# A change to a kernel

A Trainium2 kernel in raw Bass. Each change is traced through the code before it is run; then its result is given, and at the end why.

## The inputs

From the reference program:

~~~python
D_MODEL = 1024
BATCH = 1
SEQ = 256
DEPTH = 2
GRID_W = 64
CTX_LEN = 256
EPS = 1e-6
A_HEADS = 4
A_HEAD_DIM = 128
A_WIDTH = A_HEADS * A_HEAD_DIM
SHORT_CONV_W = 5
DELTA_CHUNK = 64
B_Q_HEADS = 8
B_KV_HEADS = 2
B_HEAD_DIM = 64
B_GROUP = B_Q_HEADS // B_KV_HEADS
B_WIDTH = B_Q_HEADS * B_HEAD_DIM
B_KV_WIDTH = B_KV_HEADS * B_HEAD_DIM
ROPE_AXIS_PAIRS = B_HEAD_DIM // 4
ROPE_THETA = 10000.0
Q_BLOCK = 128
OFF_Z_A = 3 * A_WIDTH
OFF_BA_A = OFF_Z_A + A_WIDTH
OFF_Q_B = OFF_BA_A + 4 * A_HEADS
OFF_K_B = OFF_Q_B + B_WIDTH
OFF_V_B = OFF_K_B + B_KV_WIDTH
HYB_IN_WIDTH = OFF_V_B + B_KV_WIDTH
MIX_WIDTH = A_WIDTH + B_WIDTH
CONF_WIDTH = D_MODEL
CONF_KERNEL = 31
FFN_HIDDEN = ((8 * D_MODEL + 3 * 256 - 1) // (3 * 256)) * 256
N_EVEN = (DEPTH + 1) // 2
N_ODD = DEPTH // 2
F32 = jnp.float32
DEPTH_2 = 1
CHUNK = 64
S5_WIDTH = 512
S5_GROUP = 16
S5_GROUPS = S5_WIDTH // S5_GROUP
S5_STATE = 64
CONV_WIDTH = 512
CONV_K = 3
ATTN_HEADS = 8
HEAD_DIM = 64
N_BRANCH = 3
def setup_inputs(seed=0):
    out = dict(first_inputs(seed))
    for name, value in second_inputs(seed + 1).items():
        if name != "x":
            out[name + "_2"] = value
    return out
def setup_inputs(seed=0):
    import zlib
    import numpy as np
    out = dict(_drawn_inputs(seed))
    spreads = {}
    factors = {'hyb_out_norm': 9.218,
     'hyb_q_norm': 8.0,
     'hyb_k_norm': 8.0,
     'conf_b_in': 6.629,
     'conf_dw_b': 4.382,
     'conf_ln_b': 7.177,
     'conf_b_out': 4.943,
     'b_gate_2': 8.0,
     's5_a_re_2': 64.0,
     's5_a_im_2': 34.496,
     's5_log_dt_2': 37.712,
     's5_b_re_2': 46.912,
     's5_b_im_2': 48.6,
     's5_c_re_2': 48.84,
     's5_c_im_2': 48.08}
    for name, (base, spread) in spreads.items():
        noise = np.random.default_rng([zlib.crc32(name.encode()), seed]).standard_normal(out[name].shape)
        drawn = base * np.exp(spread * noise) if base else spread * noise
        out[name] = __import__('jax').numpy.asarray(drawn.astype(out[name].dtype))
    for name, factor in factors.items():
        out[name] = (out[name] * factor).astype(out[name].dtype)
    return out
~~~

## The kernel

This version passes the check below. Parts that the changes do not touch are left out, as marked.

~~~python
from contextlib import ExitStack
import numpy as np
import concourse.bass as bass
from concourse import mybir
F32 = mybir.dt.float32
F32R = mybir.dt.float32r
BF16 = mybir.dt.bfloat16
ALU = mybir.AluOpType
ACT = mybir.ActivationFunctionType
AXX = mybir.AxisListType.X
P = 128
D = 1024
T = 256
KT = D // P
TT = T // P
EPS = 1e-6
# ... lines 17 to 30 left out
LEVELS = 7
# ... lines 32 to 37 left out
MOD_C = 384
# ... lines 39 to 50 left out
SLOT = 3072
# ... lines 52 to 57 left out
FIRST = {_name: CHUNK[_name, 0] for _name, _, _ in STREAM}
# ... lines 59 to 71 left out
    at, out = 0, {}
# ... lines 73 to 106 left out
        self.engine, self.sem, self.n = engine, sem, 0
    def mark(self, ins):
        self.n += 1
        ins.then_inc(self.sem, 1)
    def sync(self):
        self.engine.wait_ge(self.sem, self.n)
# ... lines 113 to 121 left out
    def turn(self, n, banks=(0, 1, 2, 3)):
        return [self.take(banks[i % len(banks)]) for i in range(n)]
BANKS = Banks()
USE = {}
def take_y(name):
    before = BANKS.n[4:7]
    USE[name] = BANKS.take(7), before
# ... lines 129 to 161 left out
USE["mod1"].append(BANKS.take(4))
# ... lines 163 to 170 stand in the diff
USE["conf_i"] = BANKS.turn(8)
USE["conv31"] = BANKS.turn(3, (2, 3))
# ... lines 173 to 180 stand in the diff
USE["in_a"] = BANKS.turn(12)
# ... lines 182 to 196 left out
USE["fa_o"] = BANKS.turn(AH // 2, (6,))
# ... lines 198 to 205 stand in the diff
DONE = []
# ... lines 207 to 239 left out
def build(nc, w, w_mod1, cols_in, rows_in, consts_in, b_out_in, c_bd_in, glu_in, b_in, x_in, ctx_in, out):
    ctx = ExitStack()
    with ctx:
        def sb(name, n, dt=F32):
            return ctx.enter_context(nc.sbuf_tensor(name, [P, n], dt))
# ... lines 245 to 248 left out
        def sem(name):
            return ctx.enter_context(nc.semaphore(name))
# ... lines 251 to 264 left out
        ybuf_t = sb("ybuf", TT * D)
        nrm_t = sb("nrm", TT * D)
        ybuf, nrm = view(ybuf_t, 0, TT, D), view(nrm_t, 0, TT, D)
        aT_t, aT_r = sb_both("aT", KT * 2 * T)
        aT = view(aT_t, 0, KT, 2 * T)
# ... lines 270 to 272 left out
        rowbc = sb("rowbc", D)
# ... lines 274 to 278 left out
        yT_t = sb("yT", KT * T)
        yT = view(yT_t, 0, KT, T)
        x_hi, x_lo = view(aT_r, 0, KT, T), view(aT_r, KT * T, KT, T)
        w_hi = [arena_r[:, at:at + SLOT] for at in (7168, 1024)]
        w_lo = [arena_r[:, at:at + SLOT] for at in (10240, 4096)]
# ... lines 284 to 288 left out
        ngain = view(sb("ngain", 7 * KT), 0, 7, KT)
        nshift = view(sb("nshift", 7 * KT), 0, 7, KT)
# ... lines 291 to 293 left out
        psum = ctx.enter_context(nc.psum_tensor("psum", [P, 8 * 512], F32))
        def bank(use):
            b = use[0] if isinstance(use, tuple) else use
            return psum[:, 512 * b:512 * b + 512]
        Y = psum[:, 2048:4096].rearrange("p (t n) -> p t n", t=TT)
        def slot(c):
            s = c % SLOTS
            return ring[:, s * SLOT:(s + 1) * SLOT]
# ... lines 302 to 312 left out
        ident, ones = const("ident"), const("ones")
# ... lines 314 to 318 left out
        def stat(n):
# ... lines 320 to 327 stand in the diff
        ptok = view(tok_t, 0, TT, HYB_T - 512)
# ... lines 329 to 341 left out
        X = view(arena, 0, 8, 512)
        XT = view(arena, 4096, 8, 512)
# ... lines 344 to 348 left out
        S = view(aT_t, 3072, 2, 512)
# ... lines 350 to 380 left out
        ring_used = sem("ring_used")
        bank_full = [sem(f"bank_full{b}") for b in range(8)]
        bank_free = [sem(f"bank_free{b}") for b in range(8)]
        x_loaded, ctx_loaded = sem("x_loaded"), sem("ctx_loaded")
# ... lines 385 to 390 left out
        cond_ready = sem("cond_ready")
# ... lines 392 to 399 stand in the diff
        split_ready = sem("split_ready")
        block_used = sem("block_used")
        x_rounded, x_split = sem("x_rounded"), sem("x_split")
        h_step = sem("h_step")
        act_on = sem("act_on")
        stored = sem("stored")
        act_c, dve_c, pool_c = sem("act_chain"), sem("dve_chain"), sem("pool_chain")
# ... lines 407 to 459 left out
        cumq = s5v().rearrange("p (t e) -> p t e", t=2)
# ... lines 461 to 467 stand in the diff
            if use[1]:
                pe.wait_ge(bank_free[use[0]], use[1])
        def wait_full(eng, use):
            eng.wait_ge(bank_full[use[0]], use[1] + 1)
        def wait_read(eng, use):
            eng.wait_ge(bank_free[use[0]], use[1] + 1)
        def filled(ins, use):
            ins.then_inc(bank_full[use[0]], 1)
        def freed(ins, use):
            ins.then_inc(bank_free[use[0]], 1)
        @block.sync
        def _(sp):
            def load(c, name, j, i=0):
                width = w[name].shape[2]
                part = w[name][j, :, :] if isinstance(i, int) else \
                    w[name][bass.ds(j + i, 1), :, :].rearrange("a p n -> p (a n)")
                sp.dma_start(slot(c)[:, 0:width], part).then_inc(ring_ready[c % SLOTS], 16)
# ... lines 485 to 492 left out
            for j in range(NMOD):
# ... lines 494 to 497 left out
                sp.dma_start(slot(j % 2), w_mod1[j, :, :]).then_inc(mod1_loaded[j % 2], 16)
            for name, n, _ in STREAM[3:]:
                c0 = FIRST[name]
                head = min(n, SLOTS)
                for j in range(head):
# ... lines 503 to 507 left out
                    wait_used(c0 + j)
                    load(c0 + j, name, j)
                turns = (n - head) // SLOTS
                if turns > 1:
                    with sp.Fori(0, turns) as i:
                        for s in range(SLOTS):
                            wait_used(c0 + head + s, i)
                            load(c0 + head + s, name, head + s, SLOTS * i)
                    head += turns * SLOTS
                for j in range(head, n):
                    wait_used(c0 + j)
                    load(c0 + j, name, j)
            for t in range(TT):
                sp.wait_ge(h_ready, 10 + t + 1)
# ... lines 522 to 524 left out
        def _(pe):
            mm = nc.tensor.matmul
            def wait_ring(c, i=0):
                pe.wait_ge(ring_ready[c % SLOTS], 16 * (c // SLOTS + 1) + 16 * i)
            def transposes(use, parts):
                wait_free(pe, use)
                for n, part in enumerate(parts):
# ... lines 532 to 542 stand in the diff
            def mod0(j):
# ... lines 544 to 550 left out
                for b in range(3):
                    at = 3584 + 2 * (3 * j + b)
                    if own:
                        for k in range(KT):
                            last = mm(psum[:, at:at + 2], slot(c)[:, k * MOD_C + b * P:k * MOD_C + (b + 1) * P],
                                      cond[:, 2 * k:2 * k + 2], start=(k == 0), stop=(k == KT - 1))
                        continue
                    if j < MOD_CTX:
# ... lines 559 to 566 stand in the diff
            def row_bc(p):
                pe.wait_ge(diag_ready, p + 1)
                for half, use in enumerate(USE["row", p]):
                    wait_free(pe, use)
                    filled(mm(bank(use), ones, diag[:, half * 512:half * 512 + 512], start=True, stop=True), use)
# ... lines 572 to 578 left out
            def out_rows(c0, lhs, p, wait=None, bias=False):
                wait_y(p)
                if bias:
                    for t in range(TT):
# ... lines 583 to 602 stand in the diff
                uses, (parts, before, _) = USE[name], FFNS[name]
# ... lines 604 to 608 left out
                def wait_part(j, part, i):
                    pe.wait_ge(split_ready, before + parts * j + part + 1 + SLOTS * parts * i)
                def block_in(j, i=0):
                    use = uses[j]
                    if isinstance(i, int):
                        wait_free(pe, use)
                    else:
                        pe.wait_ge(bank_free[use[0]], use[1] + i)
                    for part in range(parts - 1):
                        wait_part(j, part, i)
                        into = bank(use)[:, part * T:(part + 1) * T]
                        for k in range(KT):
                            at = part * D + k * P
                            hi, lo = w_hi[j % 2][:, at:at + P], w_lo[j % 2][:, at:at + P]
                            mm(into, hi, x_hi[:, k, :], start=(k == 0), stop=False)
# ... lines 624 to 629 stand in the diff
                    pe.wait_ge(bank_free[use[0]], use[1] + 1 + i)
                    for t in range(TT):
                        hi, lo = (x[:, j % 2, t * P:(t + 1) * P] for x in (h_hi, h_lo))
                        for act_part, w_part in ((hi, w_hi), (hi, w_lo), (lo, w_hi)):
                            for half in range(2):
# ... lines 635 to 648 stand in the diff
                        block_in(j, i)
                        block_out(j - 1, i)
                for j in range(2 + SLOTS * turns, n):
                    block_in(j)
# ... lines 653 to 673 left out
            uses = iter(USE["hyb_t"])
# ... lines 675 to 836 left out
            row_bc(0)
# ... lines 838 to 855 stand in the diff
                wait_read(pe, USE["conf_i"][c])
# ... lines 857 to 865 left out
            for n, src in enumerate((cc, csq)):
# ... lines 867 to 869 left out
                for i, k in enumerate(order):
# ... lines 871 to 874 left out
                    last = mm(bank(use)[:, 0:T], ones, src[:, k, :], start=(i == 0), stop=(i == KT - 1))
                filled(last, use)
# ... lines 877 to 888 stand in the diff
                    c, use = FIRST[name] + b // per, USE[name][b]
# ... lines 890 to 892 left out
                    if name == "in_v":
                        t = b % 2
                        for k in range(KT):
                            last = mm(bank(use)[:, 0:V2C], aT[:, k, t * P:(t + 1) * P],
# ... lines 897 to 903 stand in the diff
                next(filler)
# ... lines 905 to 998 left out
            for j in range(8):
# ... lines 1000 to 1003 left out
                for part in range(2):
                    use = USE["branch"][2 * j + part]
                    wait_free(pe, use)
                    for br in ((0, 1), (2,))[part]:
                        for k in range(4):
                            wat = at + (4 * br + k) * P
                            last = mm(bank(use)[:, (br % 2) * T:(br % 2 + 1) * T], slot(c)[:, wat:wat + P],
                                      ys[br][:, k, :], start=(k == 0), stop=(k == 3))
# ... lines 1012 to 1020 stand in the diff
            fn = nc.scalar.activation
# ... lines 1022 to 1024 left out
            act.dma_start(h, x_in.rearrange("(t p) n -> p t n", p=P)).then_inc(x_loaded, 16)
# ... lines 1026 to 1029 left out
            def norm_stats(i):
                src = ybuf if i == 0 else h
                for t in range(TT):
                    if i == 0:
                        act.wait_ge(ctx_loaded, 16)
                    elif i == 1:
# ... lines 1036 to 1071 stand in the diff
                    if part == 0:
                        act.wait_ge(ring_ready[c % SLOTS], 16 * (c // SLOTS + 1) + 16 * i)
                    if j >= 2 and part == 0:
                        act.wait_ge(bank_full[uses[j - 2][0]], uses[j - 2][1] + 1 + i)
# ... lines 1076 to 1078 left out
                    fn(w_hi[j % 2][:, at], slot(c)[:, at], ACT.Copy).then_inc(split_hi, 1)
            def ffn(name, n, func):
                uses, parts = USE[name], FFNS[name][0]
                def one(j, i=0):
                    if j + 1 < n:
                        split(name, j + 1, range(parts - 1), i)
                    act.wait_ge(bank_full[uses[j][0]], uses[j][1] + 1 + i)
                    if j >= 2:
                        act.wait_ge(bank_free[uses[j - 2][0]], uses[j - 2][1] + 1 + i)
                    fn(sg[:, j % 2, :], bank(uses[j])[:, 0:T], func).then_inc(act_on, 1)
# ... lines 1089 to 1093 left out
                with act.Fori(0, turns) as i:
                    for q in range(SLOTS):
# ... lines 1096 to 1101 stand in the diff
            norm_evac(0)
            norm_evac(1)
            act.wait_ge(margins, 1)
            for b, use in enumerate(USE["hyb_f"]):
# ... lines 1106 to 1108 left out
            uses = iter(USE["hyb_t"])
# ... lines 1110 to 1132 left out
            fn(att_ss, att_ss, ACT.Sqrt).then_inc(att_sd, 1)
# ... lines 1134 to 1182 left out
            fn(g_a, g_a, ACT.Ln, bias=1.0).then_inc(sp_ready, 1)
            for n, use in enumerate(USE["to_feat"]):
                wait_full(act, use)
                dst = kT[:, n // 2, :, (n % 2) * P:(n % 2 + 1) * P] if n < 4 else qT[:, :, (n - 4) * P:(n - 3) * P]
# ... lines 1187 to 1208 left out
            fn(ro_ss, ro_ss, ACT.Sqrt).then_inc(ro_sd, 1)
            for t, use in enumerate(USE["y_t"]):
                wait_full(act, use)
                freed(fn(yT[:, 0:4, t * P:(t + 1) * P], bank(use).rearrange("p (a b) -> p a b", a=NH), ACT.Copy), use)
            row_copy(0)
            split("ffn0", 0, range(3))
            post_stats(0)
# ... lines 1216 to 1222 stand in the diff
            ffn("ffn0", NF, ACT.Silu)
# ... lines 1224 to 1228 left out
            for c in range(8):
# ... lines 1230 to 1233 left out
                fn(csig[:, c % 2, :], bank(use)[:, T:2 * T], ACT.Sigmoid,
                   bias=col("conf_b_in")[:, 8 + c:9 + c]).then_inc(csig_ready, 1)
# ... lines 1236 to 1238 left out
            for k in range(KT):
                act.wait_ge(ln_x, k + 1)
                fn(csq[:, k, :], cc[:, k, :], ACT.Square).then_inc(csq_done, 1)
            wait_read(act, USE["ln"][1])
            fn(crs, crs, ACT.Sqrt).then_inc(ln_sd, 1)
            for k in range(KT):
                act.wait_ge(csq_ready, k + 1)
                fn(cout[:, k, :], csq[:, k, :], ACT.Silu, scale=col("conf_ln_g")[:, k:k + 1],
                   bias=col("conf_ln_b")[:, k:k + 1]).then_inc(conf_out, 1)
# ... lines 1248 to 1252 left out
            fn(sin_h, phi, ACT.Sin, scale=PI).then_inc(s5_trig, 1)
            fn(cos_h, s5_b, ACT.Sin, scale=-PI, bias=halfpi[:, :]).then_inc(s5_trig, 1)
            act.wait_ge(s5_arg, 2)
            fn(trig_tmp[:, 2, :], trig_tmp[:, 0, :], ACT.Sin, scale=PI).then_inc(s5_trig, 1)
            fn(trig_tmp[:, 3, :], trig_tmp[:, 1, :], ACT.Sin, scale=-PI, bias=halfpi[:, :]).then_inc(s5_trig, 1)
            row_copy(2)
            act.wait_ge(bbar_ready, 1)
            split("ffn1", 0, range(3))
# ... lines 1261 to 1267 stand in the diff
            norm_evac(5)
# ... lines 1269 to 1304 left out
            for n in range(NATT + 5):
                if n < NATT:
# ... lines 1307 to 1312 left out
                    fn(fa_p[:, n % 3, 0:width], fa_p[:, n % 3, 0:width], ACT.Exp, bias=fa_max[:, n:n + 1],
                       accum_out=fa_sum[:, n:n + 1]).then_inc(fa_exp, 1)
# ... lines 1315 to 1336 left out
            row_copy(4)
            act.wait_ge(merged, 8)
            split("ff", 0, range(2))
# ... lines 1340 to 1346 stand in the diff
        def _(dve):
            v = nc.vector
            tt, ts, stt = v.tensor_tensor, v.tensor_scalar, v.scalar_tensor_tensor
            ch = Chain(dve, dve_c)
            def mod(layer, vectors):
                if layer == 0:
                    dve.wait_ge(ring_used, len(MOD0_PE))
                    src = psum[:, 3584:3680].rearrange("p (n c) -> p n c", c=2)
# ... lines 1355 to 1393 left out
            def mod_steps(layer, j):
# ... lines 1395 to 1412 left out
                for k in range(KT):
                    if k:
                        dve.wait_ge(mac, mac_n[0])
                    for n, (dst, which, width) in enumerate(todo):
                        part = chunk[:, k * MOD_C:(k + 1) * MOD_C]
# ... lines 1418 to 1428 left out
            mac_n = [0]
# ... lines 1430 to 1485 stand in the diff
                    dve.wait_ge(split_hi, before + parts * j + part + 1 + SLOTS * parts * i)
                    at = slice(part * D, part * D + D)
                    tt(w_lo[j % 2][:, at], slot(c)[:, at], w_hi[j % 2][:, at].bitcast(F32), ALU.subtract).then_inc(split_ready, 1)
            def ffn(name, n, base, second):
                uses, (parts, _, used) = USE[name], FFNS[name]
                def one(j, i=0):
# ... lines 1492 to 1494 left out
                    if j:
                        dve.wait_ge(bank_free[uses[j - 1][0]], uses[j - 1][1] + 1 + i)
                    step = 2 * (base + j) + 2 * SLOTS * i
                    tt(h_tmp, sg[:, j % 2, :], bank(uses[j])[:, second:second + T], ALU.mult).then_inc(h_step, 1)
# ... lines 1499 to 1517 left out
            first = [j for j in range(MOD_CTX) if j not in MOD0_PE]
# ... lines 1519 to 1524 stand in the diff
            mod(0, (0, 1))
# ... lines 1526 to 1549 left out
            mean_eps(att_ss, att_ss, AHD).then_inc(att_ms, 1)
            dve.wait_ge(att_sd, 1)
            v.reciprocal(att_r, att_ss).then_inc(att_rs, 1)
# ... lines 1553 to 1555 left out
            def att_scale(n):
                wait_read(dve, USE["att_s"][n])
                ch(v.reciprocal(att_inv[:, n:n + 1], att_sum[:, n:n + 1]))
                ts(att_p[:, n % 3, :], att_p[:, n % 3, :], att_inv[:, n:n + 1], None, ALU.mult).then_inc(att_norm, 1)
# ... lines 1560 to 1629 left out
            for s in range(4):
# ... lines 1631 to 1660 left out
                for d in range(2):
                    st = ORDER[d][s]
                    if s >= 2:
                        use = USE["os", s, d]
                        wait_full(dve, use)
                        dst = o_sum[:, st, :] if s == 2 else tmp_st[:, d, :]
# ... lines 1667 to 1676 left out
            mean_eps(ro_ss, ro_ss, HD).then_inc(ro_ms, 1)
# ... lines 1678 to 1680 left out
            for t in range(TT):
                ch(tt(quad(ymix[:, t, :]), quad(o_sum[:, t, :]), bc_in(ro_r[:, 4 * t:4 * t + 4], P), ALU.mult))
                ch(tt(quad(ymix[:, t, :]), quad(ymix[:, t, :]), bc_out(row("out_norm"), NH), ALU.mult))
# ... lines 1684 to 1692 stand in the diff
            norm_scale(3)
            norm_evac(3)
            row_diag(2)
# ... lines 1696 to 1797 left out
            for g2 in range(2):
                r = slice(64 * g2, 64 * g2 + 64)
                for part, (x, y, op) in enumerate(((w0, w1, ALU.subtract), (w2, w3, ALU.add))):
                    dst = bbd[r, part, :, :].rearrange("p a (q g e) -> p (a q) g e", q=4, g=2)[:, :, g2, :]
# ... lines 1802 to 1804 left out
            ch.mark(stt(small_trig[:, 1, :, :].rearrange("p i t -> p (i t)"), f2, 2.0, f3, ALU.mult, ALU.mult))
            ch(stt(small_trig[:, 0, :, :].rearrange("p i t -> p (i t)"), f2, -2.0, f2, ALU.mult, ALU.mult))
# ... lines 1807 to 1816 stand in the diff
            norm_evac(5)
            def forget(step):
                if step == 0:
# ... lines 1820 to 1822 left out
                    stt(lf_a, lf_z, -1.0, lf_z, ALU.mult, ALU.max).then_inc(logf_in, 1)
                elif step == 1:
                    dve.wait_ge(logf_sp, 1)
                    stt(logf, lf_z, 0.0, lf_a, ALU.min, ALU.subtract).then_inc(logf_ready, 1)
# ... lines 1827 to 1844 left out
            def keys_diag(n):
                kt, h0 = n // 2, 4 * (n % 2)
                tt(quad(cdiag[:, n % 2, :]), bc_out(ident, 4), bc_in(cumq[:, kt, h0:h0 + 4], P), ALU.mult).then_inc(cdiag_ready, 1)
# ... lines 1848 to 1892 left out
            for n in range(NATT):
# ... lines 1894 to 1899 left out
                bias = ck1[:, a, :] if t else ck0[:, a, :]
# ... lines 1901 to 1903 left out
                ts(fa_max[:, n:n + 1], fa_max[:, n:n + 1], -1.0, None, ALU.mult).then_inc(fa_mx, 1)
# ... lines 1905 to 1924 left out
            for j in range(8):
# ... lines 1926 to 1935 left out
                ch(tt(m_a[:, 0:T], m_a[:, 0:T], m_a[:, T:2 * T], ALU.add))
# ... lines 1937 to 1946 stand in the diff
        def _(pool):
            gp = nc.gpsimd
            tt = gp.tensor_tensor
            ch = Chain(pool, pool_c)
            quad = lambda x: x.rearrange("p (a b) -> p a b", a=NH)
# ... lines 1952 to 1957 stand in the diff
            for use in USE["hyb_t"][6:10]:
                wait_read(pool, use)
            for st in range(4):
                src = ptok[:, st, 768:784] if st < 2 else pctx[:, st - 2, 256:272]
                gp.tensor_copy(ba[:, st, :], src).then_inc(ba_ready, 1)
# ... lines 1963 to 1993 left out
            gp.memset(tick[:, :], 0.0).then_inc(att_rope, 1)
# ... lines 1995 to 2002 left out
            for st in range(4):
                for d in range(2):
                    if d:
                        wait_read(pool, USE["kk"][st])
# ... lines 2007 to 2017 left out
            for s in range(3):
                for d in range(2):
                    st = ORDER[d][s]
# ... lines 2021 to 2027 stand in the diff
                for half, dst in enumerate(tap_diags[n % 2]):
                    taps = min(16, CONF_K - 16 * half)
                    at = CONF_K * CONV_PE[n] + 16 * half
                    tt(dst[:, 0:taps * P].rearrange("p (a b) -> p a b", a=taps), bc_out(ident, taps),
# ... lines 2032 to 2036 left out
            ch.mark(gp.memset(bbd.rearrange("p a b c -> p (a b c)"), 0.0))
            ch.sync()
# ... lines 2039 to 2045 stand in the diff
            def tables(i):
# ... lines 2047 to 2064 left out
            for n in range(4):
                kt, h0 = n // 2, 4 * (n % 2)
                wait_read(pool, USE["cum_k"][n])
                dst = ck1[:, h0:h0 + 4, P:2 * P] if kt else ck0[:, h0:h0 + 4, :]
                tt(dst, dst, bc_out(const("neg_b"), 4), ALU.subtract).then_inc(masked, 1)
# ... lines 2070 to 2149 left out
def kernel(**inputs):
# ... lines 2151 to 2154 left out
    at = {k: nc.dram_tensor(f"in_{k}", x.shape, F32, kind="ExternalInput").ap() for k, x in arrays.items()}
# ... lines 2156 to 2160 left out
~~~

## The check

Each version is built for the chip and then run in the instruction-level simulator with its race detector on. The run must end, and the outputs must be finite and agree with the reference within bounds. A version can fail by a data race, a semaphore race, a deadlock, NaN or inf, wrong values, a read of memory that it has not written, or a refusal by the build. The simulator fills memory that was never written with NaN and refuses most reads of bytes that still belong to an earlier tile.

## Change 1, to the kernel above

~~~diff
--- before.py
+++ after.py
@@ -163,8 +163,8 @@
 USE["y_t"] = BANKS.turn(2, (0, 1))
 USE["row", 0] = BANKS.turn(2, (2, 3))
 take_y(("y", 0))
-USE["norm2"] = BANKS.turn(4)
 USE["row", 1] = BANKS.turn(2, (0, 1))
+USE["norm2"] = BANKS.turn(4, (2, 3, 0, 1))
 USE["ffn0"] = BANKS.turn(NF)
 take_y(("y", 1))
 USE["norm3"] = BANKS.turn(4, (2, 3, 0, 1))
@@ -173,8 +173,8 @@
 USE["ln"] = BANKS.turn(2, (0, 1))
 USE["row", 2] = BANKS.turn(2, (2, 3))
 take_y(("y", 2))
-USE["norm4"] = BANKS.turn(4)
 USE["row", 3] = BANKS.turn(2, (0, 1))
+USE["norm4"] = BANKS.turn(4, (2, 3, 0, 1))
 USE["ffn1"] = BANKS.turn(NF)
 take_y(("y", 3))
 USE["norm5"] = BANKS.turn(4, (2, 3, 0, 1))
@@ -198,8 +198,8 @@
 USE["branch"] = BANKS.turn(16)
 USE["row", 4] = BANKS.turn(2, (0, 1))
 take_y(("y", 4))
-USE["norm6"] = BANKS.turn(4, (2, 3, 0, 1))
 USE["row", 5] = BANKS.turn(2, (2, 3))
+USE["norm6"] = BANKS.turn(4)
 USE["ff"] = BANKS.turn(NF2)
 take_y(("y", 5))
 FFNS = {"ffn0": (3, 0, 0), "ffn1": (3, 3 * NF, NF - 1), "ff": (2, 6 * NF, 2 * NF - 2)}
@@ -320,8 +320,8 @@
             _at[0] += n
             assert _at[0] <= 700
             return small[:, _at[0] - n:_at[0]]
-        nss, nms, nsd, nrs = stat(14), stat(14), stat(14), stat(14)
-        pss, pms, psd, prs = stat(12), stat(12), stat(12), stat(12)
+        nss, nsd, nrs = stat(14), stat(14), stat(14)
+        pss, psd, prs = stat(12), stat(12), stat(12)
         cv = view(arena, 0, 12, 2, T)
         cin = view(arena, 8192, 12, 2, T + 4)
         zgate = view(z_t, 0, TT, 512)
@@ -392,8 +392,11 @@
         zeros_ready = sem("zeros_ready")
         margins = sem("margins")
         mod_ready = sem("mod_ready")
-        norm_ss, norm_ms, norm_sd, norm_x = (sem(f"norm_{x}") for x in ("ss", "ms", "sd", "x"))
-        post_ss, post_ms, post_sd = (sem(f"post_{x}") for x in ("ss", "ms", "sd"))
+        norm_ss, norm_sd, norm_x = (sem(f"norm_{x}") for x in ("ss", "sd", "x"))
+        post_ss, post_sd = (sem(f"post_{x}") for x in ("ss", "sd"))
+        y_first = sem("y_first")
+        y_gained = sem("y_gained")
+        eps_ready = sem("eps_ready")
         h_ready = sem("h_ready")
         diag_ready = sem("diag_ready")
         split_hi = sem("split_hi")
@@ -461,7 +464,7 @@
         fa_max, fa_sum, fa_inv = s5v(), s5v(), s5v()
         bc_arr = view(arena, 12328, 2, 256)
         glu_sig = view(yT_t, 1536, 2, T)
-        halfpi, tick, vtick = sb("halfpi", 1), sb("tick", 1), sb("vtick", 1)
+        halfpi, epsb, tick, vtick = sb("halfpi", 1), sb("epsb", 1), sb("tick", 1), sb("vtick", 1)
         m_ab, m_c = view(nrm_t, 0, 2, 512), view(nrm_t, 1024, 2, T)
         block = ctx.enter_context(nc.Block())
         def wait_free(pe, use):
@@ -532,11 +535,18 @@
                     last = nc.tensor.transpose(bank(use)[:, n * P:(n + 1) * P], part, ident)
                 filled(last, use)
             def norm(i):
-                pe.wait_ge(norm_x, 2 * (i + 1))
                 src = ybuf if i == 0 else nrm
-                for kp, use in enumerate(USE[f"norm{i}"]):
-                    transposes(use, [src[:, t, k * P:(k + 1) * P]
-                                     for k in (2 * kp, 2 * kp + 1) for t in range(TT)])
+                for t in range(TT):
+                    pe.wait_ge(norm_x, 2 * i + t + 1)
+                    for kp, use in enumerate(USE[f"norm{i}"]):
+                        if t == 0:
+                            wait_free(pe, use)
+                        for j in range(2):
+                            k = 2 * kp + j
+                            last = nc.tensor.transpose(bank(use)[:, j * T + t * P:j * T + (t + 1) * P],
+                                                       src[:, t, k * P:(k + 1) * P], ident)
+                        if t == TT - 1:
+                            filled(last, use)
             def wait_aT(i):
                 for use in USE[f"norm{i}"]:
                     wait_read(pe, use)
@@ -559,8 +569,10 @@
                         mm(psum[:, at + 1:at + 2], macs_ctx[:, n % 2, b * P:(b + 1) * P], ones[:, 0:1], start=True, stop=True)
                     last = mm(psum[:, at:at + 1], macs[:, n % 4, b * P:(b + 1) * P], ones[:, 0:1], start=True, stop=True)
                 last.then_inc(ring_used if own else mod_mm, 1)
-            def feature_block(use, weights, rhs, out_at=0):
+            def feature_block(use, weights, rhs, out_at=0, fresh=None):
                 for k in range(KT):
+                    if fresh is not None and k % 2 == 0:
+                        wait_read(pe, USE[f"norm{fresh}"][k // 2])
                     last = mm(bank(use)[:, out_at:out_at + rhs(k).shape[1]],
                               weights[:, k * P:(k + 1) * P], rhs(k), start=(k == 0), stop=(k == KT - 1))
                 return last
@@ -583,20 +595,30 @@
                         for half in range(2):
                             mm(Y[:, t, half * 512:half * 512 + 512], ones[0:1, :],
                                brow[0:1, half * 512:half * 512 + 512], start=True, stop=False)
-                for c in range(4):
+                def rows_of(c, kk, t):
+                    k = 2 * c + kk
+                    for half in range(2):
+                        at = kk * D + half * 512
+                        last = mm(Y[:, t, half * 512:half * 512 + 512],
+                                  lhs[:, k, t * P:(t + 1) * P], slot(c0 + c)[:, at:at + 512],
+                                  start=(k == 0 and not bias), stop=(k == KT - 1))
+                    return last
+                for c in range(3):
                     wait_ring(c0 + c)
                     for kk in range(2):
-                        k = 2 * c + kk
                         if wait:
-                            wait(k)
+                            wait(2 * c + kk)
                         for t in range(TT):
-                            for half in range(2):
-                                at = kk * D + half * 512
-                                last = mm(Y[:, t, half * 512:half * 512 + 512],
-                                          lhs[:, k, t * P:(t + 1) * P], slot(c0 + c)[:, at:at + 512],
-                                          start=(k == 0 and not bias), stop=(k == KT - 1))
-                    if c < 3:
-                        last.then_inc(ring_used, 1)
+                            last = rows_of(c, kk, t)
+                    last.then_inc(ring_used, 1)
+                wait_ring(c0 + 3)
+                for t in range(TT):
+                    for kk in range(2):
+                        if wait and t == 0:
+                            wait(6 + kk)
+                        last = rows_of(3, kk, t)
+                    if t == 0:
+                        last.then_inc(y_first, 1)
                     else:
                         filled(last, USE["y", p][0])
             def ffn(name, n, p):
@@ -624,6 +646,28 @@
                             mm(into, hi, x_lo[:, k, :], start=False, stop=False)
                             last = mm(into, lo, x_hi[:, k, :], start=False, stop=(k == KT - 1))
                     filled(last, use)
+                def block_first():
+                    use = uses[0]
+                    wait_free(pe, use)
+                    def part_of(part, w_of, x, k, **flags):
+                        at = part * D + k * P
+                        return mm(bank(use)[:, part * T:(part + 1) * T], w_of[0][:, at:at + P], x[:, k, :],
+                                  skip_group_check=True, **flags)
+                    norm_n = {1: 0, 3: 1, 5: 2}[p]
+                    for part in range(parts - 1):
+                        wait_part(0, part, 0)
+                    for k in range(KT):
+                        if k % 2 == 0:
+                            pe.wait_ge(x_rounded, 4 * norm_n + k // 2 + 1)
+                        for part in range(parts - 1):
+                            part_of(part, w_hi, x_hi, k, start=(k == 0 and part == 0), stop=False)
+                            part_of(part, w_lo, x_hi, k, start=False, stop=False)
+                    for k in range(KT):
+                        if k % 2 == 0:
+                            pe.wait_ge(x_split, 4 * norm_n + k // 2 + 1)
+                        for part in range(parts - 1):
+                            last = part_of(part, w_hi, x_lo, k, start=False, stop=(k == KT - 1))
+                    filled(last, use)
                 def block_out(j, i=0, stop=False):
                     use, at = uses[j], (parts - 1) * D
                     wait_part(j, parts - 1, i)
@@ -635,14 +679,15 @@
                                 last = mm(Y[:, t, half * 512:half * 512 + 512], act_part,
                                           w_part[j % 2][:, at + half * 512:at + half * 512 + 512],
                                           start=False, stop=stop and act_part is lo)
+                        if stop and t == 0:
+                            last.then_inc(y_first, 1)
                     if stop:
                         filled(last, USE["y", p][0])
                     else:
                         last.then_inc(block_used, 1)
-                for j in range(2):
-                    block_in(j)
-                    if j:
-                        block_out(0)
+                block_first()
+                block_in(1)
+                block_out(0)
                 turns = (n - 2) // SLOTS
                 with pe.Fori(0, turns) as i:
                     for j in range(2, 2 + SLOTS):
@@ -838,18 +883,16 @@
             for use in USE["y_t"] + USE["att_o"]:
                 wait_read(pe, use)
             out_rows(FIRST["hyb_o"], yT, 0)
+            row_bc(1)
             norm(2)
-            row_bc(1)
-            pe.wait_ge(x_split, 4)
             ffn("ffn0", NF, 1)
             norm(3)
-            wait_aT(3)
             c0 = FIRST["conf_i"]
             for c in range(8):
                 wait_ring(c0 + c)
                 use = USE["conf_i"][c]
                 wait_free(pe, use)
-                feature_block(use, slot(c0 + c)[:, 0:D], lambda k: aT[:, k, 0:T])
+                feature_block(use, slot(c0 + c)[:, 0:D], lambda k: aT[:, k, 0:T], fresh=None if c else 3)
                 filled(feature_block(use, slot(c0 + c)[:, D:2 * D], lambda k: aT[:, k, 0:T], T), use)
             for n, c in enumerate(CONV_PE):
                 use = USE["conv31"][n]
@@ -877,12 +920,10 @@
             row_bc(2)
             pe.wait_ge(brow_loaded, 16)
             out_rows(FIRST["conf_o"], cout, 2, lambda k: pe.wait_ge(conf_out, k + 1), True)
+            row_bc(3)
             norm(4)
-            row_bc(3)
-            pe.wait_ge(x_split, 8)
             ffn("ffn1", NF, 3)
             norm(5)
-            wait_aT(5)
             def projections():
                 for name, b in BLOCKS3:
                     per = 2 if name == "in_v" else 3
@@ -897,7 +938,8 @@
                                       slot(c)[:, k * V2C:(k + 1) * V2C], start=(k == 0), stop=(k == KT - 1))
                         filled(last, use)
                     else:
-                        filled(feature_block(use, slot(c)[:, (b % 3) * D:(b % 3 + 1) * D], lambda k: aT[:, k, 0:T]), use)
+                        filled(feature_block(use, slot(c)[:, (b % 3) * D:(b % 3 + 1) * D], lambda k: aT[:, k, 0:T],
+                                             fresh=5 if (name, b) == ("in_a", 0) else None), use)
                     yield
             filler = projections()
             for _ in range(4):
@@ -1012,9 +1054,8 @@
                     filled(last, use)
             row_bc(4)
             out_rows(FIRST["out2"], mT, 4, lambda k: pe.wait_ge(merged, k + 1))
+            row_bc(5)
             norm(6)
-            row_bc(5)
-            pe.wait_ge(x_split, 12)
             ffn("ff", NF2, 5)
         @block.scalar
         def _(act):
@@ -1036,36 +1077,48 @@
                         act.wait_ge(x_loaded, 16)
                     else:
                         act.wait_ge(h_ready, 2 * (i - 2) + t + 1)
-                    fn(nrm[:, t, :], src[:, t, :], ACT.Square,
-                       accum_out=nss[:, 2 * i + t:2 * i + t + 1]).then_inc(norm_ss, 1)
-                act.wait_ge(norm_ms, i + 1)
-                fn(nsd[:, 2 * i:2 * i + 2], nms[:, 2 * i:2 * i + 2], ACT.Sqrt).then_inc(norm_sd, 1)
+                    at = 2 * i + t
+                    fn(nrm[:, t, :], src[:, t, :], ACT.Square, accum_out=nss[:, at:at + 1]).then_inc(norm_ss, 1)
+                    act.wait_ge(norm_ss, at + 1)
+                    fn(nsd[:, at:at + 1], nss[:, at:at + 1], ACT.Sqrt, scale=1.0 / D, bias=epsb[:, :]).then_inc(norm_sd, 1)
+                    if t == 0 and i in (2, 4, 6):
+                        row_copy(i - 1)
             def norm_evac(i):
+                if i in (2, 4, 6):
+                    for kp, use in enumerate(USE[f"norm{i}"]):
+                        wait_full(act, use)
+                        for j in range(2):
+                            k = 2 * kp + j
+                            last = fn(x_hi[:, k, :], bank(use)[:, j * T:(j + 1) * T], ACT.Identity,
+                                      scale=ngain[:, i, k:k + 1], bias=nshift[:, i, k:k + 1])
+                        last.then_inc(x_rounded, 1)
+                    return
                 at = T if i == 0 else 0
                 for kp in (1, 3):
                     use = USE[f"norm{i}"][kp]
                     wait_full(act, use)
                     for j in range(2):
                         k = 2 * kp + j
-                        dst = yT[:, k, :] if i in (2, 4, 6) else aT[:, k, at:at + T]
-                        last = fn(dst, bank(use)[:, j * T:(j + 1) * T], ACT.Identity,
+                        last = fn(aT[:, k, at:at + T], bank(use)[:, j * T:(j + 1) * T], ACT.Identity,
                                   scale=ngain[:, i, k:k + 1], bias=nshift[:, i, k:k + 1])
                     freed(last, use)
-                    if i in (2, 4, 6):
-                        wait_read(act, use)
-                        fn(x_hi[:, 2 * kp:2 * kp + 2, :], yT[:, 2 * kp:2 * kp + 2, :], ACT.Copy).then_inc(x_rounded, 1)
             def row_copy(p):
+                if p:
+                    act.wait_ge(y_gained, 2 * p)
                 for half, use in enumerate(USE["row", p]):
                     wait_full(act, use)
                     freed(fn(rowbc[:, half * 512:half * 512 + 512], bank(use), ACT.Copy), use)
             def post_stats(p):
                 use = USE["y", p][0]
-                wait_full(act, use)
                 for t in range(TT):
-                    fn(ybuf[:, t, :], Y[:, t, :], ACT.Square,
-                       accum_out=pss[:, 2 * p + t:2 * p + t + 1]).then_inc(post_ss, 1)
-                act.wait_ge(post_ms, p + 1)
-                fn(psd[:, 2 * p:2 * p + 2], pms[:, 2 * p:2 * p + 2], ACT.Sqrt).then_inc(post_sd, 1)
+                    at = 2 * p + t
+                    if t == 0:
+                        act.wait_ge(y_first, p + 1)
+                    else:
+                        wait_full(act, use)
+                    fn(nrm[:, t, :], Y[:, t, :], ACT.Square, accum_out=pss[:, at:at + 1]).then_inc(post_ss, 1)
+                    act.wait_ge(post_ss, at + 1)
+                    fn(psd[:, at:at + 1], pss[:, at:at + 1], ACT.Sqrt, scale=1.0 / D, bias=epsb[:, :]).then_inc(post_sd, 1)
             def split(name, j, todo, i=0):
                 (parts, _, used), uses, c = FFNS[name], USE[name], CHUNK[name, j]
                 for part in todo:
@@ -1096,6 +1149,7 @@
                         one(2 + q, i)
                 for j in range(2 + SLOTS * turns, n):
                     one(j)
+            act.wait_ge(eps_ready, 1)
             norm_stats(0)
             norm_stats(1)
             act.wait_ge(mod_ready, 1)
@@ -1216,7 +1270,6 @@
             norm_stats(2)
             act.wait_ge(mod_ready, 2)
             norm_evac(2)
-            row_copy(1)
             act.dma_start(tok_t[:, 1024:2048], c_bd_in).then_inc(late_loaded, 16)
             act.dma_start(arena[:, 15400:15912], glu_in).then_inc(late_loaded, 16)
             act.dma_start(brow[0:1, :], b_out_in).then_inc(brow_loaded, 16)
@@ -1261,7 +1314,6 @@
             post_stats(2)
             norm_stats(4)
             norm_evac(4)
-            row_copy(3)
             ffn("ffn1", NF, ACT.Silu)
             post_stats(3)
             norm_stats(5)
@@ -1340,7 +1392,6 @@
             post_stats(4)
             norm_stats(6)
             norm_evac(6)
-            row_copy(5)
             ffn("ff", NF2, ACT.Relu)
             post_stats(5)
         @block.vector
@@ -1430,56 +1481,57 @@
             def mean_eps(out, src, n):
                 return ts(out, src, 1.0 / n, EPS, ALU.mult, ALU.add)
             def norm_scale(i):
-                dve.wait_ge(norm_ss, 2 * (i + 1))
-                mean_eps(nms[:, 2 * i:2 * i + 2], nss[:, 2 * i:2 * i + 2], D).then_inc(norm_ms, 1)
-                dve.wait_ge(norm_sd, i + 1)
-                ch(v.reciprocal(nrs[:, 2 * i:2 * i + 2], nsd[:, 2 * i:2 * i + 2]))
                 src, dst = (ybuf, ybuf) if i == 0 else (h, nrm)
-                if i == 1:
-                    dve.wait_ge(x_loaded, 16)
                 for t in range(TT):
-                    ts(dst[:, t, :], src[:, t, :], nrs[:, 2 * i + t:2 * i + t + 1], None, ALU.mult).then_inc(norm_x, 1)
+                    at = 2 * i + t
+                    dve.wait_ge(norm_sd, at + 1)
+                    ch(v.reciprocal(nrs[:, at:at + 1], nsd[:, at:at + 1]))
+                    ts(dst[:, t, :], src[:, t, :], nrs[:, at:at + 1], None, ALU.mult).then_inc(norm_x, 1)
             def norm_evac(i):
+                if i in (2, 4, 6):
+                    pair = lambda x, kp: x[:, 2 * kp:2 * kp + 2, :]
+                    for kp, use in enumerate(USE[f"norm{i}"]):
+                        wait_full(dve, use)
+                        for j in range(2):
+                            k = 2 * kp + j
+                            ch.mark(ts(yT[:, k, :], bank(use)[:, j * T:(j + 1) * T],
+                                       ngain[:, i, k:k + 1], nshift[:, i, k:k + 1], ALU.mult, ALU.add))
+                        ch.sync()
+                        dve.wait_ge(x_rounded, 2 * (i - 2) + kp + 1)
+                        freed(tt(pair(x_lo, kp), pair(yT, kp), pair(x_hi, kp).bitcast(F32), ALU.subtract), use)
+                        wait_read(dve, use)
+                        v.memset(vtick[:, :], 0.0).then_inc(x_split, 1)
+                    return
                 at = T if i == 0 else 0
                 for kp in (0, 2):
                     use = USE[f"norm{i}"][kp]
                     wait_full(dve, use)
                     for j in range(2):
                         k = 2 * kp + j
-                        dst = yT[:, k, :] if i in (2, 4, 6) else aT[:, k, at:at + T]
-                        last = ts(dst, bank(use)[:, j * T:(j + 1) * T],
+                        last = ts(aT[:, k, at:at + T], bank(use)[:, j * T:(j + 1) * T],
                                   ngain[:, i, k:k + 1], nshift[:, i, k:k + 1], ALU.mult, ALU.add)
                     freed(last, use)
-                if i in (2, 4, 6):
-                    pair = lambda x, kp: x[:, 2 * kp:2 * kp + 2, :]
-                    for kp in (0, 2):
-                        wait_read(dve, USE[f"norm{i}"][kp])
-                        ch.mark(v.tensor_copy(pair(x_hi, kp), pair(yT, kp)))
-                    ch.sync()
-                    for n, kp in enumerate((0, 2, 1, 3)):
-                        if n >= 2:
-                            dve.wait_ge(x_rounded, i - 2 + n - 1)
-                        tt(pair(x_lo, kp), pair(yT, kp), pair(x_hi, kp).bitcast(F32), ALU.subtract).then_inc(x_split, 1)
             def row_diag(p):
                 if p:
                     wait_full(dve, USE["row", p - 1][1])
                 tt(view(diag, 0, KT, P), bc_out(ident, KT), bc_in(pcol[:, p, :], P), ALU.mult).then_inc(diag_ready, 1)
             def post(p):
-                dve.wait_ge(post_ss, 2 * (p + 1))
-                mean_eps(pms[:, 2 * p:2 * p + 2], pss[:, 2 * p:2 * p + 2], D).then_inc(post_ms, 1)
-                dve.wait_ge(post_sd, p + 1)
-                ch(v.reciprocal(prs[:, 2 * p:2 * p + 2], psd[:, 2 * p:2 * p + 2]))
                 for use in USE["row", p]:
                     wait_read(dve, use)
                 use = USE["y", p][0]
                 for t in range(TT):
-                    last = stt(ybuf[:, t, :], Y[:, t, :], prs[:, 2 * p + t:2 * p + t + 1], rowbc[:, :], ALU.mult, ALU.mult)
+                    at = 2 * p + t
                     if t == 0:
-                        ch(last)
+                        dve.wait_ge(y_first, p + 1)
                     else:
-                        freed(last, use)
-                        wait_read(dve, use)
-                    tt(h[:, t, :], h[:, t, :], ybuf[:, t, :], ALU.add).then_inc(h_ready, 1)
+                        wait_full(dve, use)
+                    tt(ybuf[:, t, :], Y[:, t, :], rowbc[:, :], ALU.mult).then_inc(y_gained, 1)
+                    dve.wait_ge(post_sd, at + 1)
+                    ch(v.reciprocal(prs[:, at:at + 1], psd[:, at:at + 1]))
+                    dve.wait_ge(y_gained, at + 1)
+                    stt(h[:, t, :], ybuf[:, t, :], prs[:, at:at + 1], h[:, t, :], ALU.mult, ALU.add).then_inc(h_ready, 1)
+                dve.wait_ge(h_ready, 2 * p + 2)
+                freed(v.memset(vtick[:, :], 0.0), use)
             def split(name, j, todo, i=0):
                 (parts, before, _), c = FFNS[name], CHUNK[name, j]
                 for part in todo:
@@ -1519,6 +1571,7 @@
             mod_sums(0, first[0])
             dve.wait_ge(ctx_loaded, 16)
             norm_scale(0)
+            dve.wait_ge(x_loaded, 16)
             norm_scale(1)
             for j in first[1:]:
                 mod_sums(0, j)
@@ -1684,9 +1737,9 @@
                 tt(ymix[:, t, :], ymix[:, t, :], zgate[:, t, :], ALU.mult).then_inc(y_mixed, 1)
             mod(1, (0, 1, 2, 3, 4, 5))
             split("ffn0", 0, range(3))
+            row_diag(1)
             post(0)
             norm_scale(2)
-            row_diag(1)
             norm_evac(2)
             ffn("ffn0", NF, 0, T)
             post(1)
@@ -1807,10 +1860,10 @@
             ch(ts(small_trig[:, 0, :, :], small_trig[:, 0, :, :], 1.0, None, ALU.add))
             v.memset(vtick[:, :], 0.0).then_inc(bbar_ready, 1)
             split("ffn1", 0, range(3))
+            row_diag(3)
             post(2)
             norm_scale(4)
             norm_evac(4)
-            row_diag(3)
             ffn("ffn1", NF, NF, T)
             post(3)
             norm_scale(5)
@@ -1937,10 +1990,10 @@
                 wait_read(dve, u1)
                 tt(mT[:, j, :], m_a[:, 0:T], m_b, ALU.add).then_inc(merged, 1)
             split("ff", 0, range(2))
+            row_diag(5)
             post(4)
             norm_scale(6)
             norm_evac(6)
-            row_diag(5)
             ffn("ff", NF2, 2 * NF, 0)
             post(5)
         @block.gpsimd
@@ -1952,6 +2005,7 @@
             cin24 = cin.rearrange("p b s t -> p (b s) t")
             ch.mark(gp.memset(cin24[:, :, 0:2], 0.0))
             ch.mark(gp.memset(cin24[:, :, T + 2:T + 4], 0.0))
+            gp.memset(epsb[:, :], EPS).then_inc(eps_ready, 1)
             gp.memset(halfpi[:, :], HALF_PI).then_inc(half_ready, 1)
             ch.sync()
             gp.memset(tick[:, :], 0.0).then_inc(margins, 1)
@@ -2021,7 +2075,7 @@
                     if s:
                         wait_full(pool, USE["ds", s - 1, d])
                     tt(quad(kt_st[:, d, :]), quad(ktok[:, st, :]), bc_in(etail[:, st, 4 * d:4 * d + 4], P), ALU.mult).then_inc(ktail_ready, 1)
-            pool.wait_ge(h_ready, 4)
+            pool.wait_ge(norm_x, 8)
             ch.mark(gp.memset(cu[:, :, 0:15], 0.0))
             ch.mark(gp.memset(cu[:, :, T + 15:T + 30], 0.0))
             def tap_matrices(n):
@@ -2039,7 +2093,7 @@
             gp.memset(tick[:, :], 0.0).then_inc(margins, 1)
             wait_full(pool, USE["conv31"][0])
             tap_matrices(2)
-            pool.wait_ge(h_ready, 8)
+            pool.wait_ge(norm_x, 12)
             ch.mark(gp.memset(cin2[:, :, 0:2], 0.0))
             ch.sync()
             gp.memset(tick[:, :], 0.0).then_inc(margins, 1)
~~~

### Trace

1. The diff, hunk by hunk.
- `USE` order: `row` 1, 3, 5 move ahead of `norm2/4/6`; rows 1 and 3 keep banks 0,1 and their norms become (2,3,0,1); row 5 keeps 2,3 and `norm6` starts at 0.
- Stats: `nms`, `pms` go. Semaphores `norm_ms`, `post_ms` go; `y_first`, `y_gained`, `eps_ready` arrive. `epsb` [P,1] is added.
- PE: `norm` goes token tile by token tile; `feature_block` takes `fresh`; `out_rows` and `block_out` signal `y_first`; `block_first` replaces the first `block_in(0)`; `row_bc` precedes `norm`; `wait_aT(3)`, `wait_aT(5)` and the waits on `x_split` go.
- ACT: `norm_stats` and `post_stats` take the root per tile with a bias; `norm_evac` writes all of `x_hi` from PSUM; `row_copy` waits on `y_gained`.
- DVE: `norm_scale`, `norm_evac`, `post`, `row_diag` order.
- Pool: `epsb` memset; two `h_ready` waits become `norm_x` waits.

2. Bank counts against PE order. `USE`: `row0`(2,3), `y0`, `row1`(0,1), `norm2`(2,3,0,1), `ffn0`. PE: `out_rows(...0)`, `row_bc(1)`, `norm(2)`, `ffn`. They match. Bank 0 in `norm2` is its third use and waits for row 1 to be freed by `row_copy(1)`. For row 5 (2,3) and `norm6` (0,1,2,3) the last two uses wait on `row_copy(5)`. Each takes two turns of banks 0 to 3 in total as before, so `ffn` counts are unchanged.

3. Can `row_copy(1)` inside `norm_stats(2)` close a cycle? It sits after t=0 and waits `y_gained >= 2`, then row 1 full. DVE `post(0)` gives `y_gained` 1, then waits `post_sd >= 1`; t=1 gives 2. ACT issued both `post_sd` roots in `post_stats(0)` before `norm_stats(2)`. PE `row_bc(1)` needs `diag_ready >= 2`, and DVE now issues `row_diag(1)` before `post(0)`; that one waits for row 0 full, already filled earlier. Then ACT t=1 waits `h_ready >= 2`. No cycle. For p=3 the wait is 6 = posts 0, 1, 2; for p=5 it is 10. Rows 2 and 4 wait 4 and 8, whose posts are earlier in DVE order. The earlier posts' reads of `rowbc` are thus finished in these cases.

4. `y_first`. In `out_rows`, c=0..2 do both tiles, then c=3 does t=0 (k=6,7) with the increment on its last matmul, then t=1 with `filled`. Y[:,0] is columns 2048..3071, banks 4,5; Y[:,1] is banks 6,7. Reads of t=0 therefore meet PE writes in other banks only. The Trainium skill says matmuls complete in program order. In `block_out` with `stop`, the t=0 increment follows the `(lo, w_hi)` half 1 matmul, the last to banks 4,5. Values: p=0..5 give 1..6, matching `p + 1`.

5. `post_stats` writes `nrm[:, t, :]`, `post` writes `ybuf[:, t, :]`, earlier than before. Can a matmul operand still be read there? Where `cout` and `mT` lie is left out. While t=1 of c=3 runs, only k=6,7 are still read. If such an operand filled one of these buffers from its start, k=6,7 would be in elements 1536..2047, the t=1 half; the t=0 write covers k=0..3. `m_ab` and `m_c` lie in `nrm_t`, but `y_first` for p=4 follows `wait(6 + kk)`, `merged >= 8`, after their reads. Earlier PE transposes of `nrm` precede `y_first` in PE order. Other overlays of these two buffers are left out.

6. `post` chain: reciprocal through `ch`, `y_gained >= at+1`, then the `stt` on `h`. Y is freed by a `vtick` memset after `h_ready >= 2p+2`; the second `post_sd` wait proves ACT has finished reading. One free per use, as before. `h` readers of the previous norm are finished: ACT's by the `norm_sd` wait, and DVE's own in `norm_scale` by `norm_x`, PE's transposes after it and DVE's `wait_full` in `norm_evac`.

7. `norm_stats`/`norm_scale`: ACT Square writes `nrm[:, t]`, waits `norm_ss >= at+1`, then the root; DVE waits `norm_sd >= at+1` before overwriting `nrm[:, t]`. For i=2, values 5 and 6. Root of `ss/D + EPS` with `epsb`: the memset of `epsb` carries `eps_ready`, ACT waits before `norm_stats(0)`; the two Pool memsets shown ahead of it carry no wait. `x_loaded` is waited before `norm_scale(1)`.

8. PE `norm`: wait `norm_x >= 2i+t+1`. Tile 0 writes columns 0..127 and 256..383, tile 1 the other two quarters, and `filled` follows tile 1. All 512 columns of each bank are written. No reader enters earlier.

9. `norm_evac` for 2, 4, 6. ACT increments `x_rounded` once per kp: 4 per norm; PE waits `4*norm_n + k//2 + 1`, DVE `2*(i-2)+kp+1`: i=4, kp=0 gives 5, i=6, kp=3 gives 12. All agree. `x_lo` is computed after `ch.sync` and `x_rounded`; `freed` on that subtraction implies both engines have read the bank. `x_split` follows `wait_read`. `block_in(1)` comes after all four `x_split`. `yT` and `x_hi` earlier users precede the norm's transposes through `norm_sd` and `norm_x`.

10. Do ACT and DVE now read the same bank together? Yes: both wait only `wait_full`, then ACT reads `bank(use)` into `x_hi` while DVE reads it into `yT`; likewise Square and the `rowbc` product on Y[:,0]. The Trainium skill's PSUM page says a ScalarE read with a VectorE read on one bank and quadrant raises a collision on the chip. The old code kept them apart by bank or by semaphore. Both accesses are reads, so no bytes depend on order; whether the simulator's detector counts two reads is not shown by the code. This stays open as the main risk.

11. `block_first`. `start` only for k=0, part 0, which clears the whole 2 KiB bank; part 1's first matmul then finds clear bits in columns 256..511 and overwrites, later ones add. Sum: hi·x_hi, lo·x_hi, hi·x_lo, the same three products as `block_in`. With two parts of `ff`, one part remains. The bank is filled after the last `x_lo` matmul. `skip_group_check` is a builder keyword whose other uses are not visible.

12. `fresh`. For c=0 of `conf_i`, k=0,2,4,6 wait the four `norm3` frees, so all of `aT` is ready before later blocks. For norm 5 only `("in_a", 0)` waits. `BLOCKS3` is left out; the `USE` line directly after `norm5` is `in_a`, which agrees with it being first.

13. Pool: `norm_x >= 8` is norm 3 finished, later than `h_ready >= 4`; `norm_x >= 12` is norm 5. Neither norm needs the margins written afterwards, so nothing hangs. `row_diag(3)` and `(5)` wait for rows 2 and 4 full, which PE has issued before `out_rows`. The small stats shrink; `epsb` adds one column.

14. Weighing. Counts, banks and values close. The riskiest new access is the shared PSUM read in step 10; for data in `norm_evac`, `wait_full` ahead of both reads and `freed` only after `x_rounded` order each against every write. A data race report over two reads is possible but unsupported by the printed check's terms for differing bytes; hidden overlays and the order of `BLOCKS3` come next. The forecast is a pass, with the bank conflict as the alternative.

Verdict before the run: it passes the check (chance of passing: 66 in 100).

### Result

The version failed with a data race.

~~~text
PsumBankConflict: PSUM bank conflict (core 0): Activation READ(psum) and the earlier DVE READ(psum) both use PSUM bank 4, partitions 0-31, and nothing orders them: the earlier instruction is DVE instruction #593 and engine Activation is only synchronized with DVE instructions through #581.
Prior Instruction I-7421 : DVE TensorTensor wait:S[y_first]>=1 out=[dt.float32@ybuf_set:[[2048, 128], [1, 1024]]] in=[dt.float32@psum_set+2048:[[4096, 128], [1, 1024]], dt.float32@rowbc_set:[[1024, 128], [1, 1024]]] op=AluOpType.mult  update:S[y_gained]++1
Current Instruction I-5493 : ACT Activation wait:S[y_first]>=1 out=[dt.float32@nrm_set:[[2048, 128], [1, 1024]], dt.float32@small_set+42:[[700, 128], [1, 1]]] in=[dt.float32@psum_set+2048:[[4096, 128], [1, 1024]], 0, 1, 0] func=ActivationFunctionType.Square  update:S[post_ss]++1
~~~

## Trying a fix

Step 10 found it: in `post(0)` the DVE product (#593) and ACT's `Square` both read bank 4 after only `y_first >= 1`. A repair can order the pair, there and in `norm_evac`; letting DVE follow ACT keeps the new tile-by-tile order.

~~~diff
--- before.py
+++ after.py
@@ -1493,4 +1493,5 @@
                     for kp, use in enumerate(USE[f"norm{i}"]):
                         wait_full(dve, use)
+                        dve.wait_ge(x_rounded, 2 * (i - 2) + kp + 1)
                         for j in range(2):
                             k = 2 * kp + j
@@ -1498,5 +1499,4 @@
                                        ngain[:, i, k:k + 1], nshift[:, i, k:k + 1], ALU.mult, ALU.add))
                         ch.sync()
-                        dve.wait_ge(x_rounded, 2 * (i - 2) + kp + 1)
                         freed(tt(pair(x_lo, kp), pair(yT, kp), pair(x_hi, kp).bitcast(F32), ALU.subtract), use)
                         wait_read(dve, use)
@@ -1526,4 +1526,5 @@
                     else:
                         wait_full(dve, use)
+                    dve.wait_ge(post_ss, at + 1)
                     tt(ybuf[:, t, :], Y[:, t, :], rowbc[:, :], ALU.mult).then_inc(y_gained, 1)
                     dve.wait_ge(post_sd, at + 1)
~~~

DVE now reads each half of Y after its Square, and each norm bank after ACT's two evacuations of it. Meanwhile ACT works on another bank. The counts match: `at + 1` squares, and four `x_rounded` per norm. ACT needs nothing from DVE for those signals, so no cycle opens. The remaining risks are hidden overlays of `nrm_t` and `ybuf_t`. Chance of passing: 73 in 100.

The patched version passed the check.

The pass confirms that DVE following ACT closes the reported conflict; the patched version was not run on a chip. The patch cures it. It gives up the overlap of DVE and ACT within one tile of Y or one norm bank. The `norm_evac` hunk was not tested alone. "ACT needs nothing from DVE" is too strong: `x_rounded` needs `norm_x` from DVE's earlier `norm_scale`, by way of PE's transposes. DVE issues that `norm_scale` before its new wait, so still no cycle opens.

## Why change 1 failed

The deciding rule is on the Trainium skill's PSUM page: two engines on one bank and quadrant at the same time collide, "reads against reads included". The passing kernel's `post` began with `dve.wait_ge(post_ss, 2 * (p + 1))`, so both squares were done before DVE read Y; its `norm_evac` gave the engines different banks. On a chip, overlapping reads would raise `PSUM_COLLISION` and mostly return wrong data, so the harm is real (not run).

The trace in hindsight. Step 10 cited the collision rule, but then reasoned "Both accesses are reads, so no bytes depend on order" and left open whether the detector counts two reads. Step 14 then called a race report over two reads "unsupported by the printed check's terms". The first is false: a colliding reader mostly gets wrong data. The second read a byte-level test into the check, which lists "a data race" without saying what counts as one; the run reported this conflict as a data race. The two `y_first` waits, side by side, showed the missing order before any run.

Step 10's other site, where `norm_evac` on both engines read `bank(use)` after `wait_full` alone, has the same fault by the same rule, though the message does not reach it. The patched version orders that site too, by its `x_rounded` wait ahead of DVE's reads.

The counts in steps 2, 3, 4 and 9 hold on recount, except the "two turns" of step 2: row 1 and `norm2` alone make six takes, and only with row 0 do they make two turns. Its conclusion stands, because the takes per bank are the same as before.

To carry over. When a change moves or drops a wait between two engines that access PSUM, check each bank and quadrant they share for something that still orders the two accesses, because even two reads that overlap there collide.
